# A change to a kernel

A Trainium2 kernel in Tile. Each change is traced through the code before it is run; then its result is given, and at the end why.

## The inputs

From the reference program:

~~~python
D_MODEL = 1024
BATCH = 1
SEQ = 1024
DEPTH = 2
PLE_DIM = 256
EPS = 1e-6
MLA_HEADS = 4
MLA_Q_RANK = 384
MLA_KV_RANK = 256
MLA_NOPE = 128
MLA_ROPE = 64
MLA_V = 128
MLA_WIDTH = MLA_HEADS * MLA_V
ROPE_THETA = 10000.0
Q_BLOCK = 128
GLA_HEADS = 4
GLA_DK = 64
GLA_DV = 128
GLA_WIDTH = GLA_HEADS * GLA_DV
GLA_GATE_RANK = 16
GLA_TAU = 16.0
GLA_CHUNK = 64
D_MIX = MLA_WIDTH + GLA_WIDTH
IN_SPLITS = (
    MLA_Q_RANK,
    MLA_KV_RANK,
    MLA_ROPE,
    MLA_WIDTH,
    GLA_HEADS * GLA_DK,
    GLA_HEADS * GLA_DK,
    GLA_WIDTH,
    GLA_GATE_RANK,
    GLA_GATE_RANK,
    GLA_WIDTH,
)
D_IN = sum(IN_SPLITS)
kernel_name = "hymba_mla_gla_bidir_encoder"
_drawn_inputs = setup_inputs
def setup_inputs(seed: int = 0) -> dict:
    key = jax.random.key(seed)
    ks = jax.random.split(key, 24)
    nrm = lambda k, shape, fan_in: jax.random.normal(k, shape, jnp.float32) * fan_in ** -0.5
    gain = lambda k, shape: 1.0 + 0.02 * jax.random.normal(k, shape, jnp.float32)
    L = DEPTH
    x = jax.random.normal(ks[0], (BATCH, SEQ, D_MODEL), jnp.float32)
    p = jax.random.normal(ks[1], (DEPTH, BATCH, SEQ, PLE_DIM), jnp.float32)
    offs = jax.random.randint(ks[2], (BATCH, 1), 0, 1024, dtype=jnp.int32)
    positions = offs + jnp.arange(SEQ, dtype=jnp.int32)[None, :]
    return {
        "x": x,
        "p": p,
        "positions": positions,
        "ln_mix": gain(ks[3], (L, D_MODEL)),
        "w_in": nrm(ks[4], (L, D_MODEL, D_IN), D_MODEL),
        "mla_q_norm": gain(ks[5], (L, MLA_Q_RANK)),
        "w_uq": nrm(ks[6], (L, MLA_Q_RANK, MLA_HEADS * (MLA_NOPE + MLA_ROPE)), MLA_Q_RANK),
        "mla_kv_norm": gain(ks[7], (L, MLA_KV_RANK)),
        "w_ukv": nrm(ks[8], (L, MLA_KV_RANK, MLA_HEADS * (MLA_NOPE + MLA_V)), MLA_KV_RANK),
        "gla_w_gate_fwd": nrm(ks[9], (L, GLA_GATE_RANK, GLA_HEADS * GLA_DK), GLA_GATE_RANK),
        "gla_b_gate_fwd": 0.1 * jax.random.normal(ks[10], (L, GLA_HEADS * GLA_DK), jnp.float32),
        "gla_w_gate_bwd": nrm(ks[11], (L, GLA_GATE_RANK, GLA_HEADS * GLA_DK), GLA_GATE_RANK),
        "gla_b_gate_bwd": 0.1 * jax.random.normal(ks[12], (L, GLA_HEADS * GLA_DK), jnp.float32),
        "gla_out_norm": gain(ks[13], (L, GLA_DV)),
        "w_out": nrm(ks[14], (L, D_MIX, D_MODEL), D_MIX),
        "ple_norm": gain(ks[15], (L, D_MODEL)),
        "w_ple_gate": nrm(ks[16], (L, D_MODEL, D_MODEL), D_MODEL),
        "w_ple_proj": nrm(ks[17], (L, PLE_DIM, D_MODEL), PLE_DIM),
        "final_norm": gain(ks[18], (D_MODEL,)),
    }
def setup_inputs(seed=0):
    import zlib
    import numpy as np
    out = dict(_drawn_inputs(seed))
    spreads = {}
    factors = {'ln_mix': 2.869,
     'mla_q_norm': 8.0,
     'mla_kv_norm': 8.0,
     'gla_b_gate_fwd': 3.733,
     'gla_b_gate_bwd': 3.884,
     'gla_out_norm': 5.47,
     'ple_norm': 195.749,
     'final_norm': 24.372}
    for name, (base, spread) in spreads.items():
        noise = np.random.default_rng([zlib.crc32(name.encode()), seed]).standard_normal(out[name].shape)
        drawn = base * np.exp(spread * noise) if base else spread * noise
        out[name] = __import__('jax').numpy.asarray(drawn.astype(out[name].dtype))
    for name, factor in factors.items():
        out[name] = (out[name] * factor).astype(out[name].dtype)
    return out
~~~

## The kernel

This version passes the check below. Parts that the changes do not touch are left out, as marked.

~~~python
from contextlib import ExitStack
import numpy as np
import concourse.bass as bass
import concourse.tile as tile
from concourse import mybir
from concourse._compat import with_exitstack
from concourse.masks import make_identity
F32 = mybir.dt.float32
F32R = mybir.dt.float32r
I32 = mybir.dt.int32
U32 = mybir.dt.uint32
AF = mybir.ActivationFunctionType
ALU = mybir.AluOpType
AX = mybir.AxisListType
PSUM = bass.MemoryType.PSUM
P = 128
S = 1024
D = 1024
DEPTH = 2
HC = 512
EPS = 1e-6
NH = 4
CH = 64
NCH = S // CH
TAU = 16.0
SCALE = 192.0 ** -0.5
T_SMALL, T_GQ, T_GK, T_GV, T_CKV, T_CQ, T_GG, T_GA = 0, 1, 3, 5, 9, 11, 14, 18
N_IN = 22
V_LN, V_QN, V_KVN, V_ON, V_PN, V_BG, V_LAYER = 0, 8, 11, 13, 14, 22, 26
V_FIN = DEPTH * V_LAYER
V_INV = V_FIN + 8
NV = V_INV + 1
@with_exitstack
def hybrid_encoder(ctx: ExitStack, tc: tile.TileContext, xT, pT, pos, vecs, w_in, wq, wk, wv,
# ... lines 35 to 37 left out
    cp = ctx.enter_context(tc.tile_pool(name="const", bufs=1))
    wp = ctx.enter_context(tc.tile_pool(name="wp", bufs=2))
    mp = ctx.enter_context(tc.tile_pool(name="mp", bufs=10))
    sp = ctx.enter_context(tc.tile_pool(name="sp", bufs=3))
    pp = ctx.enter_context(tc.tile_pool(name="pp", bufs=2, space=PSUM))
    def dram(shape, name):
        return tc.dram_tile(shape, F32, name=name)
    ident = cp.tile([P, P], F32, name="ident")
    make_identity(nc, ident)
    ones = cp.tile([P, 1], F32, name="ones")
    nc.vector.memset(ones, 1.0)
    ones_r = cp.tile([P, P], F32R, name="ones_r")
    nc.vector.memset(ones_r.bitcast(F32), 1.0)
    mask_f = cp.tile([P, P], F32, name="mask_f")
    mask_b = cp.tile([P, P], F32, name="mask_b")
# ... lines 53 to 58 left out
    vec = cp.tile([P, NV], F32, name="vec")
    nc.sync.dma_start(vec, vecs)
    def bank2(tag="mm"):
        return pp.tile([P, 2, HC], F32, tag=tag, name="ps")
    def flat(t):
        return t.rearrange("p a b -> p (a b)")
    def st(shape=(P, S), dt=F32, name="st"):
        return sp.tile(list(shape), dt, tag="st", name=name)
    def mt(dt=F32, shape=(P, S), name="mt"):
        return mp.tile(list(shape), dt, tag="m", name=name)
    def dump(name, ap):
        if name in dbg:
            nc.sync.dma_start(dbg[name], ap)
    def split(hi, lo, src):
        nc.scalar.activation(hi, src, AF.Copy)
        nc.vector.tensor_tensor(lo, src, hi.bitcast(F32), op=ALU.subtract)
    def split_gain(hi, lo, src, g):
        nc.scalar.activation(hi, src, AF.Copy, scale=g)
        nc.vector.scalar_tensor_tensor(lo, src, g, hi.bitcast(F32), op0=ALU.mult, op1=ALU.subtract)
    def load_split(src, n):
        raw = wp.tile([P, HC], F32, tag="wr", name="wr", bufs=2)
        hi = wp.tile([P, HC], F32R, tag="wh", name="wh", bufs=3)
        lo = wp.tile([P, HC], F32R, tag="wl", name="wl", bufs=3)
        nc.sync.dma_start(raw[:, :n], src)
        split(hi[:, :n], lo[:, :n], raw[:, :n])
        return hi, lo
    def load_w8(src):
        ops = []
        for half in range(2):
            hi, lo = load_split(src[:, half * HC:(half + 1) * HC], HC)
            ops += [(hi[:, k * P:(k + 1) * P], lo[:, k * P:(k + 1) * P]) for k in range(4)]
        return ops
    def mm3(ps, ws, xs):
        n = len(ws)
        for i, ((wh, wl), (xh, xl)) in enumerate(zip(ws, xs)):
            for j, (a, b) in enumerate(((wh, xh), (wl, xh), (wh, xl))):
                for c in range(2):
                    nc.tensor.matmul(ps[:, c, :], lhsT=a, rhs=b[:, c * HC:(c + 1) * HC],
                                     start=(i == 0 and j == 0), stop=(i == n - 1 and j == 2))
    def rstd(acc, width):
        hi, lo = st(dt=F32R, name="sqh"), st(dt=F32R, name="sql")
        split(hi, lo, acc)
        ps = bank2("aux")
        for c in range(2):
            for n, part in enumerate((hi, lo)):
                nc.tensor.matmul(ps[:, c, :], lhsT=ones_r, rhs=part[:, c * HC:(c + 1) * HC],
                                 start=(n == 0), stop=(n == 1))
        r = sp.tile([P, S], F32, tag="rs", name="rs", bufs=2)
        nc.vector.transpose(r, flat(ps))
        a = cp.tile([P, 32], F32, tag="nwa", name="nwa", bufs=2)
        y = cp.tile([P, 32], F32, tag="nwy", name="nwy", bufs=2)
        t = cp.tile([P, 32], F32, tag="nwt", name="nwt", bufs=2)
        nc.vector.tensor_scalar(a, r.rearrange("p (b i) -> p b i", i=32)[:, :, 0], 1.0 / width, EPS,
                                op0=ALU.mult, op1=ALU.add)
        nc.vector.tensor_scalar(y.bitcast(I32), a.bitcast(I32), 1, None, op0=ALU.arith_shift_right)
        nc.vector.tensor_scalar(y.bitcast(I32), y.bitcast(I32), -1.0, float(0x5F3759DF),
                                op0=ALU.mult, op1=ALU.add)
        for _ in range(3):
            nc.vector.tensor_tensor(t, y, y, op=ALU.mult)
            nc.vector.tensor_tensor(t, t, a, op=ALU.mult)
            nc.vector.tensor_scalar(t, t, -0.5, 1.5, op0=ALU.mult, op1=ALU.add)
            nc.vector.tensor_tensor(y, y, t, op=ALU.mult)
        nc.vector.transpose(r, y.unsqueeze(2).to_broadcast((P, 32, 32)))
        return r
    class SquareSum:
        def __init__(self):
            self.acc = None
        def add(self, t):
            if self.acc is None:
                self.acc = sp.tile([P, S], F32, tag="rs", name="acc", bufs=2)
                nc.scalar.activation(self.acc, t, AF.Square)
            else:
                q = st(name="sq")
                nc.scalar.activation(q, t, AF.Square)
                nc.gpsimd.tensor_tensor(self.acc, self.acc, q, op=ALU.add)
    projd = [dram([8, P, S], f"projd{i}") for i in range(DEPTH)]
    h1d = dram([8, P, S], "h1d")
    cosd = dram([P, S], "cosd")
    sind = dram([P, S], "sind")
    def region(name, side):
        cm = tc.tile_pool(name=name, bufs=1, side=side)
        return cm, cm.__enter__()
    LEFT, RIGHT = "left", "right"
    cmX, px = region("x0", LEFT)
    xs = []
    sq = SquareSum()
    for k in range(8):
        raw = st(name="xraw")
        nc.sync.dma_start(raw, xT[k])
        hi = px.tile([P, S], F32R, name=f"x0h{k}")
        lo = px.tile([P, S], F32R, name=f"x0l{k}")
        split_gain(hi, lo, raw, vec[:, V_LN + k:V_LN + k + 1])
        sq.add(raw)
        xs.append((hi, lo))
    cm0, p0 = region("p0", RIGHT)
    posi = p0.tile([P, S], I32, name="posi")
    nc.gpsimd.dma_start(posi, pos.to_broadcast((P, S)))
    ang = p0.tile([P, S], F32, name="ang")
    nc.vector.tensor_copy(ang, posi)
    nc.vector.tensor_scalar(ang, ang, vec[:, V_INV:V_INV + 1], None, op0=ALU.mult)
    MAGIC = 12582912.0
    TWO_PI = 2.0 * np.pi
    C1 = 6.28125
    C2 = float(np.float32(np.round((TWO_PI - C1) * 2 ** 20) / 2 ** 20))
    C3 = float(np.float32(TWO_PI - C1 - C2))
    for dst, quarter in ((sind, 0.0), (cosd, 0.25)):
        kk = p0.tile([P, S], F32, tag="kk", name="kk", bufs=2)
        r = p0.tile([P, S], F32, tag="rr", name="rr", bufs=2)
        nc.vector.tensor_scalar(kk, ang, 1.0 / TWO_PI, quarter, op0=ALU.mult, op1=ALU.add)
        nc.vector.tensor_scalar(kk, kk, MAGIC, None, op0=ALU.add)
        nc.vector.tensor_scalar(kk, kk, -MAGIC, None, op0=ALU.add)
        nc.vector.scalar_tensor_tensor(r, kk, -C1, ang, op0=ALU.mult, op1=ALU.add)
        nc.vector.scalar_tensor_tensor(r, kk, -C2, r, op0=ALU.mult, op1=ALU.add)
        nc.vector.scalar_tensor_tensor(r, kk, -C3, r, op0=ALU.mult, op1=ALU.add)
        if quarter:
            nc.vector.tensor_scalar(r, r, float(np.pi / 2), None, op0=ALU.add)
        nc.vector.tensor_scalar(r, r, 3.1415925, -3.1415925, op0=ALU.min, op1=ALU.max)
        nc.scalar.activation(r, r, AF.Sin)
        nc.sync.dma_start(dst, r)
    for i in range(DEPTH):
        ps_ops = []
        for k in range(2):
            raw = p0.tile([P, S], F32, tag="praw", name="praw", bufs=2)
            nc.sync.dma_start(raw, pT[i, k])
            hi = p0.tile([P, S], F32R, tag="ph", name="ph", bufs=4)
            lo = p0.tile([P, S], F32R, tag="pl", name="pl", bufs=4)
            split(hi, lo, raw)
            ps_ops.append((hi, lo))
        for g in range(4):
            hi, lo = load_split(w_proj[i, g], HC)
            for c in range(2):
                ps = bank2()
                mm3(ps, [(hi[:, (k * 2 + c) * P:(k * 2 + c + 1) * P],
                          lo[:, (k * 2 + c) * P:(k * 2 + c + 1) * P]) for k in range(2)], ps_ops)
                o = st(name="po")
                nc.scalar.activation(o, flat(ps), AF.Copy)
                nc.sync.dma_start(projd[i][g * 2 + c], o)
    cm0.__exit__(None, None, None)
    for L in range(DEPTH):
        vb = L * V_LAYER
        sideA, sideB = (LEFT, RIGHT) if L % 2 == 0 else (RIGHT, LEFT)
        def gv(off, j):
            return vec[:, vb + off + j:vb + off + j + 1]
        gqd, gkd = dram([2 * P, S], f"gqd{L}"), dram([2 * P, S], f"gkd{L}")
        ggd, gad = dram([4, P, S], f"ggd{L}"), dram([4, P, S], f"gad{L}")
        ygd = dram([4, P, S], f"ygd{L}")
        qd = dram([NH, 2, 2, P, HC], f"qd{L}")
        r_x = rstd(sq.acc, D)
        cmG, pg = region(f"g{L}", sideB)
        lr = pg.tile([32, S], F32, name="lr")
        ab = pg.tile([P, S], F32, name="ab")
        nc.gpsimd.memset(ab, 0.0)
        def in_tile(t):
            ps = bank2()
            mm3(ps, load_w8(w_in[L, t]), xs)
            return ps
        def in_small():
            ps = in_tile(T_SMALL)
            nc.vector.tensor_tensor(lr, flat(ps)[0:32], r_x[0:32], op=ALU.mult)
            kr = st(name="kr")
            nc.vector.tensor_tensor(kr[64:128], flat(ps)[64:128], r_x[64:128], op=ALU.mult)
            krd = dram([64, S], f"krd{L}")
            nc.sync.dma_start(krd, kr[64:128])
            return krd
        def in_qk(t, j, dst, scale):
            ps = in_tile(t + j)
            o = st(name="gqk")
            nc.vector.scalar_tensor_tensor(o, flat(ps), scale, r_x, op0=ALU.mult, op1=ALU.mult)
            nc.sync.dma_start(dst[j * P:(j + 1) * P], o)
        def in_v(h):
            ps = in_tile(T_GV + h)
            o = st(name="gvT")
            nc.vector.tensor_tensor(o, flat(ps), r_x, op=ALU.mult)
            pt = bank2("aux")
            fp = flat(pt)
            for b in range(8):
                nc.tensor.transpose(out=fp[:, b * P:(b + 1) * P], in_=o[:, b * P:(b + 1) * P], identity=ident)
            v = pg.tile([P, 8, P], F32, tag="v", name="gv", bufs=2)
            nc.scalar.activation(v.rearrange("p a b -> p (a b)"), fp, AF.Copy)
            return v
        def in_gate(t, j, dst):
            ps = in_tile(t + j)
            o = st(name="gate")
            nc.vector.tensor_tensor(o, flat(ps), r_x, op=ALU.mult)
            nc.scalar.activation(o, o, AF.Silu)
            nc.sync.dma_start(dst[j], o)
        def gla_head(h, v):
            def gt(name):
                return pg.tile([P, S], F32, tag="g", name=name, bufs=6)
            wzt = pg.tile([32, P], F32, tag="wz", name="wzt", bufs=1)
            nc.sync.dma_start(wzt, wz[L, h])
            q2 = pg.tile([P, S], F32, tag="q2", name="q2", bufs=1)
            k2 = pg.tile([P, S], F32, tag="k2", name="k2", bufs=1)
            for t2, src in ((q2, gqd), (k2, gkd)):
                for half in range(2):
                    nc.sync.dma_start(t2[half * CH:(half + 1) * CH], src[h * CH:(h + 1) * CH])
            ps = bank2("aux")
            for c in range(2):
                nc.tensor.matmul(ps[:, c, :], lhsT=wzt, rhs=lr[:, c * HC:(c + 1) * HC], start=True, stop=True)
            z, a = gt("z"), gt("a")
            bg = gv(V_BG, h)
            nc.scalar.activation(z, flat(ps), AF.Identity, bias=bg)
            nc.scalar.activation(a, flat(ps), AF.Abs, bias=bg)
            nc.scalar.activation(a, a, AF.Exp, scale=-1.0)
            nc.scalar.activation(a, a, AF.Ln, bias=1.0)
            nc.vector.scalar_tensor_tensor(z, z, 0.0, a, op0=ALU.min, op1=ALU.subtract)
            b = gt("b")
            nc.vector.tensor_tensor_scan(b[0:CH], rmask[0:CH], z[0:CH], 0.0, op0=ALU.mult, op1=ALU.add)
            nc.vector.tensor_tensor_scan(b[CH:P, ::-1], rmask[CH:P], z[CH:P, ::-1], 0.0, op0=ALU.mult, op1=ALU.add)
            b3 = b.rearrange("p (n c) -> p n c", c=CH)
            ref = pg.tile([P, NCH], F32, tag="ref", name="ref", bufs=2)
            last = pg.tile([P, NCH], F32, tag="last", name="last", bufs=2)
            for rows, ri, li in ((slice(0, CH), CH // 2 - 1, CH - 1), (slice(CH, P), CH // 2, 0)):
                nc.vector.tensor_copy(ref[rows], b3[rows, :, ri])
                nc.vector.tensor_copy(last[rows], b3[rows, :, li])
            d = gt("d")
            nc.vector.tensor_tensor(d.rearrange("p (n c) -> p n c", c=CH), b3,
                                    ref.unsqueeze(2).to_broadcast((P, NCH, CH)), op=ALU.subtract)
            nc.vector.tensor_tensor(ref, last, ref, op=ALU.subtract)
            nc.scalar.activation(ref, ref, AF.Exp, scale=1.0 / TAU)
            nc.scalar.activation(last, last, AF.Exp, scale=1.0 / TAU)
            beta, alpha = ref, last
            qi = gt("qi")
            nc.scalar.activation(qi, d, AF.Exp, scale=1.0 / TAU)
            nc.scalar.activation(d, d, AF.Exp, scale=-1.0 / TAU)
            nc.scalar.activation(b, b, AF.Exp, scale=1.0 / TAU)
            nc.vector.tensor_tensor(d, d, k2, op=ALU.mult)
            nc.vector.tensor_tensor(qi, qi, q2, op=ALU.mult)
            nc.gpsimd.tensor_tensor(b, b, q2, op=ALU.mult)
            ki, qb = d, b
            pt = bank2("aux")
            fp = flat(pt)
            for t in range(8):
                nc.tensor.transpose(out=fp[:, t * P:(t + 1) * P], in_=ki[:, t * P:(t + 1) * P], identity=ident)
            kT = pg.tile([P, 8, P], F32, tag="kT", name="kT")
            nc.scalar.activation(kT.rearrange("p a b -> p (a b)"), fp, AF.Copy)
            at = gt("at")
            nc.gpsimd.memset(at, 0.0)
            blocks = [(at, slice(0, CH), mask_f, flat(bank2("aux"))), (ab, slice(CH, P), mask_b, flat(bank2("aux")))]
            for t in range(8):
                c = slice(t * P, (t + 1) * P)
                for acc, rows, mask, fa in blocks:
                    nc.tensor.matmul(fa[:, c], lhsT=ki[rows, c], rhs=qi[rows, c], start=True, stop=True)
            for acc, rows, mask, fa in blocks:
                nc.vector.copy_predicated(acc.rearrange("p (n c) -> p n c", c=P),
                                          mask.bitcast(U32).unsqueeze(1).to_broadcast((P, 8, P)),
                                          fa.rearrange("p (n c) -> p n c", c=P))
            nc.gpsimd.tensor_tensor(at, at, ab, op=ALU.add)
            sT = pg.tile([P, NCH, P], F32, tag="sT", name="sT")
            nc.gpsimd.memset(sT[0:CH, 0, :], 0.0)
            nc.gpsimd.memset(sT[CH:P, NCH - 1, :], 0.0)
            for half in range(2):
                pu = bank2("aux")
                ups = [pu[:, j % 2, (j // 2) * P:(j // 2 + 1) * P] for j in range(8)]
                for j in range(8):
                    c = half * 8 + j
                    rows = slice((c % 2) * CH, (c % 2) * CH + CH)
                    nc.tensor.matmul(ups[j], lhsT=kT[rows, c // 2, :], rhs=v[rows, c // 2, :],
                                     start=True, stop=True)
                for j in range(8):
                    c = half * 8 + j
                    if c < NCH - 1:
                        nc.scalar.activation(sT[0:CH, c + 1, :], ups[j][0:CH], AF.Copy,
                                             scale=beta[0:CH, c:c + 1])
                    if c > 0:
                        nc.scalar.activation(sT[CH:P, c - 1, :], ups[j][CH:P], AF.Copy,
                                             scale=beta[CH:P, c:c + 1])
            for c in range(1, NCH - 1):
                nc.vector.scalar_tensor_tensor(sT[0:CH, c + 1, :], sT[0:CH, c, :], alpha[0:CH, c:c + 1],
                                               sT[0:CH, c + 1, :], op0=ALU.mult, op1=ALU.add)
                e = NCH - 1 - c
                nc.vector.scalar_tensor_tensor(sT[CH:P, e - 1, :], sT[CH:P, e, :], alpha[CH:P, e:e + 1],
                                               sT[CH:P, e - 1, :], op0=ALU.mult, op1=ALU.add)
            po = bank2("aux")
            fo = flat(po)
            for t in range(8):
                c = slice(t * P, (t + 1) * P)
                nc.tensor.matmul(fo[:, c], lhsT=v[:, t, :], rhs=at[:, c], start=True, stop=False)
                for j in range(2):
                    n = 2 * t + j
                    cc = slice(n * CH, (n + 1) * CH)
                    nc.tensor.matmul(fo[:, cc], lhsT=sT[:, n, :], rhs=qb[:, cc], start=False, stop=(j == 1))
            o = gt("o")
            nc.scalar.activation(o, fo, AF.Copy)
            s2 = SquareSum()
            s2.add(o)
            r = rstd(s2.acc, P)
            nc.vector.scalar_tensor_tensor(o, o, gv(V_ON, 0), r, op0=ALU.mult, op1=ALU.mult)
            gg = st(name="gg")
            nc.sync.dma_start(gg, ggd[h])
            nc.vector.tensor_tensor(o, o, gg, op=ALU.mult)
            nc.sync.dma_start(ygd[h], o)
        rmask = pg.tile([P, S], mybir.dt.bfloat16, name="rmask")
        nc.gpsimd.memset(rmask, 1.0)
        nc.gpsimd.memset(rmask.rearrange("p (n c) -> p n c", c=CH)[:, :, 0:1], 0.0)
        krd = in_small()
        for j in range(4):
            in_gate(T_GG, j, ggd)
        for j in range(2):
            in_qk(T_GQ, j, gqd, 64.0 ** -0.5)
            in_qk(T_GK, j, gkd, 1.0)
            for h in (2 * j, 2 * j + 1):
                gla_head(h, in_v(h))
        def latent(t0, n, off, width):
            raws = []
            s2 = SquareSum()
            for j in range(n):
                ps = in_tile(t0 + j)
                o = st(name="craw") if j == n - 1 else mt(name="craw")
                nc.vector.tensor_tensor(o, flat(ps), r_x, op=ALU.mult)
                s2.add(o)
                raws.append(o)
            r = rstd(s2.acc, width)
            res = []
            for j in range(n):
                nc.vector.scalar_tensor_tensor(raws[j], raws[j], gv(off, j), r, op0=ALU.mult, op1=ALU.mult)
                hi, lo = mt(F32R, name="ch"), mt(F32R, name="cl")
                split(hi, lo, raws[j])
                res.append((hi, lo))
            return res
        ckv = latent(T_CKV, 2, V_KVN, 256)
        cq = latent(T_CQ, 3, V_QN, 384)
# ... lines 381 to 384 left out
        def sl(dt=F32, shape=(P, S), name="s"):
            return p1.tile(list(shape), dt, tag="s", name=name, bufs=8)
# ... lines 387 to 395 left out
        qs = [p1.tile([P, S], F32R, tag="qs", name=f"qs{h}", bufs=4) for h in range(NH)]
# ... lines 397 to 418 left out
        def qtile(name):
            return p2.tile([P, HC], F32R, tag=name, name=name, bufs=3)
# ... lines 421 to 434 left out
        ym = [p1.tile([P, S], F32, tag="ym", name=f"ym{h}", bufs=4) for h in range(NH)]
        def make_k(h):
            hi, lo = load_split(wk[L, h], 2 * P)
            ps = bank2()
            mm3(ps, [(hi[:, k * P:(k + 1) * P], lo[:, k * P:(k + 1) * P]) for k in range(2)], ckv)
            kh = p2.tile([P, S], F32R, tag="kh", name="kh", bufs=2)
            kll = p2.tile([P, S], F32R, tag="kl", name="kll", bufs=2)
            split(kh, kll, flat(ps))
            return kh, kll
        def make_v(pair):
            hi, lo = load_split(wv[L, pair], 4 * P)
            vs = []
            for j in range(2):
                vs.append((p2.tile([P, 8, P], F32R, tag="vh", name="vh", bufs=2),
                           p2.tile([P, 8, P], F32R, tag="vl", name="vl", bufs=2)))
            for half in range(2):
# ... lines 451 to 461 left out
                for j in range(2):
                    src = ps[:, :, j * P:(j + 1) * P]
                    ts = slice(half * 4, half * 4 + 4)
                    split(vs[j][0][:, ts, :], vs[j][1][:, ts, :], src)
            return vs
        def unit(h, c, kk, vv):
            kh, kll = kk
            vh, vl = vv
            cs = slice(c * HC, (c + 1) * HC)
            qh, ql = qtile("qh"), qtile("ql")
            for part, t in ((0, qh), (1, ql)):
                nc.sync.dma_start(t.bitcast(F32), qd[h, c, part])
            ss = []
            for pc in range(4):
                ps = bank2("aux")
                for j in range(2):
                    kt = slice((2 * pc + j) * P, (2 * pc + j + 1) * P)
                    ops = ((kh[:, kt], qh), (kll[:, kt], qh), (kh[:, kt], ql),
                           (ks[:, kt], qs[h][:, cs]), (kl[0:64, kt], qs[h][0:64, cs]))
                    for n, (a, b) in enumerate(ops):
                        nc.tensor.matmul(ps[:, j, :], lhsT=a, rhs=b, start=(n == 0), stop=(n == len(ops) - 1))
                s = sl(name="sc")
                nc.scalar.activation(s, flat(ps), AF.Copy)
                ss.append(s)
            m = mt(name="mx")
            nc.vector.tensor_tensor(m, ss[0], ss[1], op=ALU.max)
            nc.vector.tensor_tensor(m, m, ss[2], op=ALU.max)
            nc.vector.tensor_tensor(m, m, ss[3], op=ALU.max)
            nc.vector.tensor_tensor(m[:, :HC], m[:, :HC], m[:, HC:], op=ALU.max)
            nc.vector.transpose(m[:, HC:], m[:, :HC])
            rq = p2.tile([P, 16], F32, tag="rq", name="rq", bufs=2)
            nc.vector.tensor_reduce(rq, m[:, HC:].rearrange("p (b i) -> p b i", i=32), axis=AX.X, op=ALU.max)
            r4 = p2.tile([32, 4, 16], F32, tag="r4", name="r4", bufs=2)
            for a in range(4):
                nc.vector.tensor_copy(r4[:, a, :], rq[a * 32:(a + 1) * 32])
            nc.vector.tensor_reduce(rq[0:32], r4.rearrange("p a b -> p b a"), axis=AX.X, op=ALU.max)
            for a in range(1, 4):
                nc.vector.tensor_copy(rq[a * 32:(a + 1) * 32], rq[0:32])
            nc.vector.transpose(m[:, :HC], rq.unsqueeze(2).to_broadcast((P, 16, 32)))
            mb = m[:, :HC].unsqueeze(1).to_broadcast((P, 2, HC))
            po = bank2()
            acc = None
            for pc in range(4):
                s = ss[pc]
                s3 = s.rearrange("p (a b) -> p a b", b=HC)
                eng = nc.gpsimd if pc == 3 else nc.vector
                eng.tensor_tensor(s3, s3, mb, op=ALU.subtract)
                nc.scalar.activation(s, s, AF.Exp, scale=SCALE)
                ph = p2.tile([P, 2, HC], F32R, tag="ph", name="ph", bufs=2)
                pl = p2.tile([P, 2, HC], F32R, tag="pl", name="pl", bufs=2)
                nc.scalar.activation(flat(ph), s, AF.Copy)
                nc.vector.tensor_tensor(flat(pl), s, flat(ph).bitcast(F32), op=ALU.subtract)
                if acc is None:
                    acc = mt(name="rsum")
                    nc.gpsimd.tensor_tensor(acc[:, :HC], s[:, :HC], s[:, HC:], op=ALU.add)
                else:
                    nc.gpsimd.tensor_tensor(acc[:, :HC], acc[:, :HC], s[:, :HC], op=ALU.add)
                    nc.gpsimd.tensor_tensor(acc[:, :HC], acc[:, :HC], s[:, HC:], op=ALU.add)
                for j in range(2):
                    kt = 2 * pc + j
                    for n, (a, b) in enumerate(((vh, ph), (vl, ph), (vh, pl))):
                        nc.tensor.matmul(po[:, 0, :], lhsT=a[:, kt, :], rhs=b[:, j, :],
                                         start=(kt == 0 and n == 0), stop=(kt == 7 and n == 2))
            for j in range(4):
                nc.tensor.matmul(po[:, 1, j:j + 1], lhsT=acc[:, j * P:(j + 1) * P], rhs=ones, start=True, stop=True)
            inv = p2.tile([P, 4], F32, tag="inv", name="inv", bufs=2)
            nc.vector.reciprocal(inv, po[:, 1, 0:4])
            for j in range(4):
                nc.tensor.transpose(out=po[:, 1, j * P:(j + 1) * P], in_=inv[:, j:j + 1].to_broadcast((P, P)),
                                    identity=ident)
            g = p2.tile([P, HC], F32, tag="ga", name="ga", bufs=2)
            nc.sync.dma_start(g, gad[h, :, cs])
            rl = acc[:, HC:]
            nc.scalar.activation(rl, po[:, 1, :], AF.Copy)
# ... lines 536 to 544 left out
        cmY, py = region(f"y{L}", sideB)
        ys = [None] * 8
        for j in range(4):
            raw = st(name="yraw")
            nc.sync.dma_start(raw, ygd[j])
            hi, lo = py.tile([P, S], F32R, name=f"yh{4 + j}"), py.tile([P, S], F32R, name=f"yl{4 + j}")
            split(hi, lo, raw)
            ys[4 + j] = (hi, lo)
        for j in range(4):
            hi, lo = py.tile([P, S], F32R, name=f"yh{j}"), py.tile([P, S], F32R, name=f"yl{j}")
# ... lines 555 to 561 left out
        for t in range(8):
# ... lines 563 to 569 left out
            hi, lo = ph_.tile([P, S], F32R, name=f"hh{t}"), ph_.tile([P, S], F32R, name=f"hl{t}")
# ... lines 571 to 581 left out
        for t in range(8):
# ... lines 583 to 592 left out
            if not last_layer:
                nc.sync.dma_start(h1d[t], hs[t])
                hi, lo = px.tile([P, S], F32R, name=f"xh{t}"), px.tile([P, S], F32R, name=f"xl{t}")
# ... lines 596 to 604 left out
def lay_out(x, p, positions, ln_mix, w_in, mla_q_norm, w_uq, mla_kv_norm, w_ukv, gla_w_gate_fwd,
            gla_b_gate_fwd, gla_w_gate_bwd, gla_b_gate_bwd, gla_out_norm, w_out, ple_norm,
            w_ple_gate, w_ple_proj, final_norm):
    A = lambda a: np.asarray(a)
# ... lines 609 to 612 left out
    pT = np.ascontiguousarray(p[:, 0].transpose(0, 2, 1)).reshape(DEPTH, 2, P, S)
    pos = A(positions).reshape(1, S).astype(np.int32)
    def tiles(w, n):
        k, c = w.shape[0] // P, w.shape[1] // n
        return w.reshape(k, P, n, c).transpose(2, 1, 0, 3).reshape(n, P, k * c)
# ... lines 618 to 658 left out
    vecs[:, V_INV] = np.tile(inv, 4)
    return dict(xT=xT, pT=pT, pos=pos, vecs=vecs, w_in=w_in_t, wq=wq_t, wk=wk_t, wv=wv_t, wz=wz,
                w_out=wo_t, w_gate=wg_t, w_proj=wp_t)
def kernel(**inputs):
# ... lines 663 to 666 left out
    args = {k[3:]: nc.dram_tensor(k, v.shape, mybir.dt.from_np(v.dtype), kind="ExternalInput").ap()
            for k, v in arrays.items()}
    out = nc.dram_tensor("out_0", (8, P, S), F32, kind="ExternalOutput").ap()
# ... lines 670 to 675 left out
~~~

## The check

Each version is built for the chip and then run in the instruction-level simulator with its race detector on. The run must end, and the outputs must be finite and agree with the reference within bounds. A version can fail by a data race, a semaphore race, a deadlock, NaN or inf, wrong values, a read of memory that it has not written, or a refusal by the build. The simulator fills memory that was never written with NaN and refuses most reads of bytes that still belong to an earlier tile. Tile gives a tile its slot at its first write; tiles of one tag take their slots in the order in which the code first writes them, while other ready work may be reordered; a deadlock over slots is found when the kernel is built.

## Change 1, to the kernel above

~~~diff
--- before.py
+++ after.py
@@ -95,20 +95,23 @@
                 for c in range(2):
                     nc.tensor.matmul(ps[:, c, :], lhsT=a, rhs=b[:, c * HC:(c + 1) * HC],
                                      start=(i == 0 and j == 0), stop=(i == n - 1 and j == 2))
-    def rstd(acc, width):
-        hi, lo = st(dt=F32R, name="sqh"), st(dt=F32R, name="sql")
-        split(hi, lo, acc)
-        ps = bank2("aux")
-        for c in range(2):
-            for n, part in enumerate((hi, lo)):
-                nc.tensor.matmul(ps[:, c, :], lhsT=ones_r, rhs=part[:, c * HC:(c + 1) * HC],
-                                 start=(n == 0), stop=(n == 1))
-        r = sp.tile([P, S], F32, tag="rs", name="rs", bufs=2)
-        nc.vector.transpose(r, flat(ps))
-        a = cp.tile([P, 32], F32, tag="nwa", name="nwa", bufs=2)
-        y = cp.tile([P, 32], F32, tag="nwy", name="nwy", bufs=2)
-        t = cp.tile([P, 32], F32, tag="nwt", name="nwt", bufs=2)
-        nc.vector.tensor_scalar(a, r.rearrange("p (b i) -> p b i", i=32)[:, :, 0], 1.0 / width, EPS,
+    def rs(dt=F32, name="rs"):
+        return sp.tile([P, S], dt, tag="rs", name=name, bufs=2)
+    def rstd(acc, width, n=S, tmp=st, res=rs):
+        hi, lo = tmp(dt=F32R, name="sqh"), tmp(dt=F32R, name="sql")
+        split(hi[:, :n], lo[:, :n], acc)
+        ps = flat(bank2("aux"))
+        for c in range(0, n, HC):
+            w = slice(c, min(c + HC, n))
+            for i, part in enumerate((hi, lo)):
+                nc.tensor.matmul(ps[:, w], lhsT=ones_r, rhs=part[:, w], start=(i == 0), stop=(i == 1))
+        r = res(name="rstd")
+        nb = n // 32
+        nc.vector.transpose(r[:, :n], ps[:, :n])
+        a = cp.tile([P, 32], F32, tag="nwa", name="nwa", bufs=2)[:, :nb]
+        y = cp.tile([P, 32], F32, tag="nwy", name="nwy", bufs=2)[:, :nb]
+        t = cp.tile([P, 32], F32, tag="nwt", name="nwt", bufs=2)[:, :nb]
+        nc.vector.tensor_scalar(a, r[:, :n].rearrange("p (b i) -> p b i", i=32)[:, :, 0], 1.0 / width, EPS,
                                 op0=ALU.mult, op1=ALU.add)
         nc.vector.tensor_scalar(y.bitcast(I32), a.bitcast(I32), 1, None, op0=ALU.arith_shift_right)
         nc.vector.tensor_scalar(y.bitcast(I32), y.bitcast(I32), -1.0, float(0x5F3759DF),
@@ -118,14 +121,14 @@
             nc.vector.tensor_tensor(t, t, a, op=ALU.mult)
             nc.vector.tensor_scalar(t, t, -0.5, 1.5, op0=ALU.mult, op1=ALU.add)
             nc.vector.tensor_tensor(y, y, t, op=ALU.mult)
-        nc.vector.transpose(r, y.unsqueeze(2).to_broadcast((P, 32, 32)))
+        nc.vector.transpose(r[:, :n], y.unsqueeze(2).to_broadcast((P, nb, 32)))
         return r
     class SquareSum:
         def __init__(self):
             self.acc = None
         def add(self, t):
             if self.acc is None:
-                self.acc = sp.tile([P, S], F32, tag="rs", name="acc", bufs=2)
+                self.acc = rs(name="acc")
                 nc.scalar.activation(self.acc, t, AF.Square)
             else:
                 q = st(name="sq")
@@ -139,6 +142,48 @@
         cm = tc.tile_pool(name=name, bufs=1, side=side)
         return cm, cm.__enter__()
     LEFT, RIGHT = "left", "right"
+    def ple_projection(i):
+        ops = []
+        for k in range(2):
+            raw = st(name="praw")
+            nc.sync.dma_start(raw, pT[i, k])
+            hi, lo = mt(F32R, name="ph"), mt(F32R, name="pl")
+            split(hi, lo, raw)
+            ops.append((hi, lo))
+        for g in range(4):
+            hi, lo = load_split(w_proj[i, g], HC)
+            for c in range(2):
+                ps = bank2()
+                mm3(ps, [(hi[:, (k * 2 + c) * P:(k * 2 + c + 1) * P],
+                          lo[:, (k * 2 + c) * P:(k * 2 + c + 1) * P]) for k in range(2)], ops)
+                o = st(name="po")
+                nc.scalar.activation(o, flat(ps), AF.Copy)
+                nc.sync.dma_start(projd[i][g * 2 + c], o)
+    def rotary_tables():
+        posi = mt(I32, name="posi")
+        nc.gpsimd.dma_start(posi, pos.to_broadcast((P, S)))
+        ang = mt(name="ang")
+        nc.vector.tensor_copy(ang, posi)
+        nc.vector.tensor_scalar(ang, ang, vec[:, V_INV:V_INV + 1], None, op0=ALU.mult)
+        MAGIC = 12582912.0
+        TWO_PI = 2.0 * np.pi
+        C1 = 6.28125
+        C2 = float(np.float32(np.round((TWO_PI - C1) * 2 ** 20) / 2 ** 20))
+        C3 = float(np.float32(TWO_PI - C1 - C2))
+        for dst, quarter in ((sind, 0.0), (cosd, 0.25)):
+            kk, r = mt(name="kk"), mt(name="rr")
+            nc.vector.tensor_scalar(kk, ang, 1.0 / TWO_PI, quarter, op0=ALU.mult, op1=ALU.add)
+            nc.vector.tensor_scalar(kk, kk, MAGIC, None, op0=ALU.add)
+            nc.vector.tensor_scalar(kk, kk, -MAGIC, None, op0=ALU.add)
+            nc.vector.scalar_tensor_tensor(r, kk, -C1, ang, op0=ALU.mult, op1=ALU.add)
+            nc.vector.scalar_tensor_tensor(r, kk, -C2, r, op0=ALU.mult, op1=ALU.add)
+            nc.vector.scalar_tensor_tensor(r, kk, -C3, r, op0=ALU.mult, op1=ALU.add)
+            if quarter:
+                nc.vector.tensor_scalar(r, r, float(np.pi / 2), None, op0=ALU.add)
+            nc.vector.tensor_scalar(r, r, 3.1415925, -3.1415925, op0=ALU.min, op1=ALU.max)
+            nc.scalar.activation(r, r, AF.Sin)
+            nc.sync.dma_start(dst, r)
+    ple_projection(0)
     cmX, px = region("x0", LEFT)
     xs = []
     sq = SquareSum()
@@ -150,50 +195,6 @@
         split_gain(hi, lo, raw, vec[:, V_LN + k:V_LN + k + 1])
         sq.add(raw)
         xs.append((hi, lo))
-    cm0, p0 = region("p0", RIGHT)
-    posi = p0.tile([P, S], I32, name="posi")
-    nc.gpsimd.dma_start(posi, pos.to_broadcast((P, S)))
-    ang = p0.tile([P, S], F32, name="ang")
-    nc.vector.tensor_copy(ang, posi)
-    nc.vector.tensor_scalar(ang, ang, vec[:, V_INV:V_INV + 1], None, op0=ALU.mult)
-    MAGIC = 12582912.0
-    TWO_PI = 2.0 * np.pi
-    C1 = 6.28125
-    C2 = float(np.float32(np.round((TWO_PI - C1) * 2 ** 20) / 2 ** 20))
-    C3 = float(np.float32(TWO_PI - C1 - C2))
-    for dst, quarter in ((sind, 0.0), (cosd, 0.25)):
-        kk = p0.tile([P, S], F32, tag="kk", name="kk", bufs=2)
-        r = p0.tile([P, S], F32, tag="rr", name="rr", bufs=2)
-        nc.vector.tensor_scalar(kk, ang, 1.0 / TWO_PI, quarter, op0=ALU.mult, op1=ALU.add)
-        nc.vector.tensor_scalar(kk, kk, MAGIC, None, op0=ALU.add)
-        nc.vector.tensor_scalar(kk, kk, -MAGIC, None, op0=ALU.add)
-        nc.vector.scalar_tensor_tensor(r, kk, -C1, ang, op0=ALU.mult, op1=ALU.add)
-        nc.vector.scalar_tensor_tensor(r, kk, -C2, r, op0=ALU.mult, op1=ALU.add)
-        nc.vector.scalar_tensor_tensor(r, kk, -C3, r, op0=ALU.mult, op1=ALU.add)
-        if quarter:
-            nc.vector.tensor_scalar(r, r, float(np.pi / 2), None, op0=ALU.add)
-        nc.vector.tensor_scalar(r, r, 3.1415925, -3.1415925, op0=ALU.min, op1=ALU.max)
-        nc.scalar.activation(r, r, AF.Sin)
-        nc.sync.dma_start(dst, r)
-    for i in range(DEPTH):
-        ps_ops = []
-        for k in range(2):
-            raw = p0.tile([P, S], F32, tag="praw", name="praw", bufs=2)
-            nc.sync.dma_start(raw, pT[i, k])
-            hi = p0.tile([P, S], F32R, tag="ph", name="ph", bufs=4)
-            lo = p0.tile([P, S], F32R, tag="pl", name="pl", bufs=4)
-            split(hi, lo, raw)
-            ps_ops.append((hi, lo))
-        for g in range(4):
-            hi, lo = load_split(w_proj[i, g], HC)
-            for c in range(2):
-                ps = bank2()
-                mm3(ps, [(hi[:, (k * 2 + c) * P:(k * 2 + c + 1) * P],
-                          lo[:, (k * 2 + c) * P:(k * 2 + c + 1) * P]) for k in range(2)], ps_ops)
-                o = st(name="po")
-                nc.scalar.activation(o, flat(ps), AF.Copy)
-                nc.sync.dma_start(projd[i][g * 2 + c], o)
-    cm0.__exit__(None, None, None)
     for L in range(DEPTH):
         vb = L * V_LAYER
         sideA, sideB = (LEFT, RIGHT) if L % 2 == 0 else (RIGHT, LEFT)
@@ -204,6 +205,8 @@
         ygd = dram([4, P, S], f"ygd{L}")
         qd = dram([NH, 2, 2, P, HC], f"qd{L}")
         r_x = rstd(sq.acc, D)
+        if L > 0:
+            ple_projection(L)
         cmG, pg = region(f"g{L}", sideB)
         lr = pg.tile([32, S], F32, name="lr")
         ab = pg.tile([P, S], F32, name="ab")
@@ -243,8 +246,8 @@
             nc.scalar.activation(o, o, AF.Silu)
             nc.sync.dma_start(dst[j], o)
         def gla_head(h, v):
-            def gt(name):
-                return pg.tile([P, S], F32, tag="g", name=name, bufs=6)
+            def gt(name, dt=F32):
+                return pg.tile([P, S], dt, tag="g", name=name, bufs=6)
             wzt = pg.tile([32, P], F32, tag="wz", name="wzt", bufs=1)
             nc.sync.dma_start(wzt, wz[L, h])
             q2 = pg.tile([P, S], F32, tag="q2", name="q2", bufs=1)
@@ -286,10 +289,12 @@
             nc.vector.tensor_tensor(qi, qi, q2, op=ALU.mult)
             nc.gpsimd.tensor_tensor(b, b, q2, op=ALU.mult)
             ki, qb = d, b
+            nc.gpsimd.tensor_tensor(k2.rearrange("p (n c) -> p n c", c=CH), ki.rearrange("p (n c) -> p n c", c=CH),
+                                    beta.unsqueeze(2).to_broadcast((P, NCH, CH)), op=ALU.mult)
             pt = bank2("aux")
             fp = flat(pt)
             for t in range(8):
-                nc.tensor.transpose(out=fp[:, t * P:(t + 1) * P], in_=ki[:, t * P:(t + 1) * P], identity=ident)
+                nc.tensor.transpose(out=fp[:, t * P:(t + 1) * P], in_=k2[:, t * P:(t + 1) * P], identity=ident)
             kT = pg.tile([P, 8, P], F32, tag="kT", name="kT")
             nc.scalar.activation(kT.rearrange("p a b -> p (a b)"), fp, AF.Copy)
             at = gt("at")
@@ -309,20 +314,22 @@
             nc.gpsimd.memset(sT[CH:P, NCH - 1, :], 0.0)
             for half in range(2):
                 pu = bank2("aux")
-                ups = [pu[:, j % 2, (j // 2) * P:(j // 2 + 1) * P] for j in range(8)]
                 for j in range(8):
                     c = half * 8 + j
                     rows = slice((c % 2) * CH, (c % 2) * CH + CH)
-                    nc.tensor.matmul(ups[j], lhsT=kT[rows, c // 2, :], rhs=v[rows, c // 2, :],
-                                     start=True, stop=True)
-                for j in range(8):
-                    c = half * 8 + j
-                    if c < NCH - 1:
-                        nc.scalar.activation(sT[0:CH, c + 1, :], ups[j][0:CH], AF.Copy,
-                                             scale=beta[0:CH, c:c + 1])
-                    if c > 0:
-                        nc.scalar.activation(sT[CH:P, c - 1, :], ups[j][CH:P], AF.Copy,
-                                             scale=beta[CH:P, c:c + 1])
+                    nc.tensor.matmul(pu[:, j % 2, (j // 2) * P:(j // 2 + 1) * P], lhsT=kT[rows, c // 2, :],
+                                     rhs=v[rows, c // 2, :], start=True, stop=True)
+                u4 = pu.rearrange("p b (n c) -> p n b c", c=P)
+                if half == 0:
+                    nc.scalar.activation(sT[0:CH, 1:9, :].rearrange("p (n b) c -> p n b c", b=2), u4[0:CH], AF.Copy)
+                    nc.scalar.activation(sT[CH:P, 0, :], u4[CH:P, 0, 1, :], AF.Copy)
+                    nc.scalar.activation(sT[CH:P, 1:7, :].rearrange("p (n b) c -> p n b c", b=2),
+                                         u4[CH:P, 1:4], AF.Copy)
+                else:
+                    nc.scalar.activation(sT[CH:P, 7:15, :].rearrange("p (n b) c -> p n b c", b=2), u4[CH:P], AF.Copy)
+                    nc.scalar.activation(sT[0:CH, 9:15, :].rearrange("p (n b) c -> p n b c", b=2),
+                                         u4[0:CH, 0:3], AF.Copy)
+                    nc.scalar.activation(sT[0:CH, 15, :], u4[0:CH, 3, 0, :], AF.Copy)
             for c in range(1, NCH - 1):
                 nc.vector.scalar_tensor_tensor(sT[0:CH, c + 1, :], sT[0:CH, c, :], alpha[0:CH, c:c + 1],
                                                sT[0:CH, c + 1, :], op0=ALU.mult, op1=ALU.add)
@@ -338,27 +345,30 @@
                     n = 2 * t + j
                     cc = slice(n * CH, (n + 1) * CH)
                     nc.tensor.matmul(fo[:, cc], lhsT=sT[:, n, :], rhs=qb[:, cc], start=False, stop=(j == 1))
-            o = gt("o")
+            o, o2 = gt("o"), gt("o2")
             nc.scalar.activation(o, fo, AF.Copy)
-            s2 = SquareSum()
-            s2.add(o)
-            r = rstd(s2.acc, P)
+            nc.scalar.activation(o2, fo, AF.Square)
+            r = rstd(o2, P, tmp=gt, res=gt)
             nc.vector.scalar_tensor_tensor(o, o, gv(V_ON, 0), r, op0=ALU.mult, op1=ALU.mult)
-            gg = st(name="gg")
-            nc.sync.dma_start(gg, ggd[h])
-            nc.vector.tensor_tensor(o, o, gg, op=ALU.mult)
-            nc.sync.dma_start(ygd[h], o)
+            def finish():
+                gg = gt("gg")
+                nc.sync.dma_start(gg, ggd[h])
+                nc.gpsimd.tensor_tensor(o, o, gg, op=ALU.mult)
+                nc.sync.dma_start(ygd[h], o)
+            return finish
         rmask = pg.tile([P, S], mybir.dt.bfloat16, name="rmask")
         nc.gpsimd.memset(rmask, 1.0)
         nc.gpsimd.memset(rmask.rearrange("p (n c) -> p n c", c=CH)[:, :, 0:1], 0.0)
         krd = in_small()
-        for j in range(4):
-            in_gate(T_GG, j, ggd)
+        if L == 0:
+            rotary_tables()
         for j in range(2):
             in_qk(T_GQ, j, gqd, 64.0 ** -0.5)
             in_qk(T_GK, j, gkd, 1.0)
             for h in (2 * j, 2 * j + 1):
-                gla_head(h, in_v(h))
+                finish = gla_head(h, in_v(h))
+                in_gate(T_GG, h, ggd)
+                finish()
         def latent(t0, n, off, width):
             raws = []
             s2 = SquareSum()
@@ -480,7 +490,7 @@
                            (ks[:, kt], qs[h][:, cs]), (kl[0:64, kt], qs[h][0:64, cs]))
                     for n, (a, b) in enumerate(ops):
                         nc.tensor.matmul(ps[:, j, :], lhsT=a, rhs=b, start=(n == 0), stop=(n == len(ops) - 1))
-                s = sl(name="sc")
+                s = st(name="sc") if pc == 3 else sl(name="sc")
                 nc.scalar.activation(s, flat(ps), AF.Copy)
                 ss.append(s)
             m = mt(name="mx")
@@ -500,19 +510,19 @@
             nc.vector.transpose(m[:, :HC], rq.unsqueeze(2).to_broadcast((P, 16, 32)))
             mb = m[:, :HC].unsqueeze(1).to_broadcast((P, 2, HC))
             po = bank2()
-            acc = None
+            for pc in (3, 0, 1, 2):
+                s3 = ss[pc].rearrange("p (a b) -> p a b", b=HC)
+                eng = nc.gpsimd if pc == 3 else nc.vector
+                eng.tensor_tensor(s3, s3, mb, op=ALU.subtract)
+            acc = mt(name="rsum")
             for pc in range(4):
                 s = ss[pc]
-                s3 = s.rearrange("p (a b) -> p a b", b=HC)
-                eng = nc.gpsimd if pc == 3 else nc.vector
-                eng.tensor_tensor(s3, s3, mb, op=ALU.subtract)
                 nc.scalar.activation(s, s, AF.Exp, scale=SCALE)
                 ph = p2.tile([P, 2, HC], F32R, tag="ph", name="ph", bufs=2)
                 pl = p2.tile([P, 2, HC], F32R, tag="pl", name="pl", bufs=2)
                 nc.scalar.activation(flat(ph), s, AF.Copy)
                 nc.vector.tensor_tensor(flat(pl), s, flat(ph).bitcast(F32), op=ALU.subtract)
-                if acc is None:
-                    acc = mt(name="rsum")
+                if pc == 0:
                     nc.gpsimd.tensor_tensor(acc[:, :HC], s[:, :HC], s[:, HC:], op=ALU.add)
                 else:
                     nc.gpsimd.tensor_tensor(acc[:, :HC], acc[:, :HC], s[:, :HC], op=ALU.add)
~~~

### Trace

1. The hunks in order:
   - `rstd` gains `n`, `tmp` and `res`, and flattens its PSUM tile. `rs` names the tag "rs" helper, and `SquareSum` uses it.
   - `ple_projection` and `rotary_tables` become functions on tags "st" and "m", and region p0 goes. Projection 0 runs before x0, and projection 1 after `r_x` of L=1.
   - `gt` takes a dtype. `k2` is overwritten with `ki*beta` and transposed.
   - The sT copies become six.
   - The head norm uses `gt` tiles, and `finish` comes after `in_gate`.
   - The rotary tables come after `in_small`.
   - In `unit`, the fourth score tile is an "st" tile, the subtractions come first and `acc` is allocated up front.

2. `rstd` with n=1024: c takes 0 and 512, so w is 0:512 and 512:1024, one 2 KiB bank each. Each bank gets hi with start, then lo with stop. This is one group per bank. `a`, `y` and `t` become full-width slices, whose bitcast and unsqueeze are view operations. The inner loop variable is `i`, so `n` survives for the later slices. The values are the old ones.

3. `rs(name="acc")` and `res(name="rstd")` match the signature `rs(dt, name)`, and `gt(name, dt)` accepts both `tmp(dt=F32R, name="sqh")` and `res(name="rstd")`. Tag "rs" has 2 slots. `r_x` holds one, and in `latent` `s2.acc` takes the other until `split` has read it; its `rstd` result follows. The heads no longer use this tag, so pressure falls.

4. `ple_projection(0)`: "st" carries praw and po, and "m" carries 4 of 10. PSUM uses "mm", and the weights use one wh/wl pair per g out of 3. mm3 pairs k=0,1 with slices (k*2+c)*P, as in the deleted block. `projd[0]` is written in full for tiles 0..7. For L=1 the call sits before cmG opens. Could "m" still be full from layer 0? The printed tail of the layer stores `hs[t]` and writes xh/xl into `px`. Its other lines are left out, but a tile whose last reader is already in program order frees without help from the new code.

5. `rotary_tables`: posi, ang, kk, rr, kk, rr take 6 of 10 "m" slots. At that point in L=0 only the finished projection tiles used "m". `vec` is loaded long before. `cosd` and `sind` are written in the first layer before `latent`. Their readers are in left-out lines; the names outside the diff context place them after the latents, and Tile tracks DRAM tiles. Layer 1 reuses the same tables.

6. Does scaling before the transpose mean the same thing? Before, `ups[j]` had dk on partitions and was scaled by `beta[p, c]`. Now column s of row p of `ki` is multiplied by `beta[p, s//64]`, transposed, and contracted over the 64 tokens of chunk c, where beta is constant. The result is algebraically equal. `ref` has had its Exp by then. `k2` was last read by `d*k2` on VectorE, and the GpSimd overwrite is a tracked WAR. The next head's DMA into `k2` (bufs=1) waits on the transposes. All GpSimd operands are in SBUF. The attention blocks still read `ki`, which is unchanged.

7. The state copies. u4[p, n, b, c] = pu[p, b, n*128+c], and j = 2n+b.
   - half 0 forward: sT 1..8 takes j 0..7, i.e. c+1.
   - half 0 backward: sT[0] takes u4[0,1], j=1; sT 1..6 takes n 1..3, j 2..7, i.e. c-1.
   - half 1 backward: c 8..15 lands in 7..14.
   - half 1 forward: c 8..13 lands in 9..14, and u4[3,0] is c=14, landing in 15.
   
   With the memsets of sT[0:64,0] and sT[64:128,15], every block has a writer before the recurrence. Source shapes [64,4,2,128] and [64,3,2,128] equal the destinations, with three free dims. Later dims never step a partition. ScalarE reading PSUM across two banks is what `flat(ps)` already does.

8. Could row tiles collide in PSUM? Even c uses rows 0:64 and odd c rows 64:128, and the bank is j % 2, equal to c % 2 because half*8 is even. Each row tile keeps its own bank, so the collision that the PSUM page of the Trainium skill describes for two row tiles in one bank does not arise. Each start is a closed group on its own columns, so cleared bits harm nothing.

9. Tag "g", 6 slots, per head: z, a, b, d, qi, at. z and a die before `at` is needed. Then o, o2, sqh, sql, rstd and gg are written. o and o2 take the places of z and a; sqh needs one more. Is anything blocking it? `b` and `at` end with the `fo` matmuls, and `ki` and `qi` ended at the block matmuls, none of which waits on sqh. gg is the sixth of the group, so all six fit even if none is freed. The next head's z is first written after gg in code, and needs o2, sqh or sql, whose readers are done. The deferral holds only `o`. No cycle over slots forms.

10. `o2` is Square of `fo`, the same numbers as Square of `o`. `fo` holds one "aux" slot until both copies end, and `rstd` takes the other. `in_gate(T_GG, h, ggd)` writes ggd[h] before `finish` reads ggd[h]; h=0..3 covers all four. `in_gate` takes "mm" and "st", neither held by the head. `finish` closes over `o` and `h` of its own call. GpSimd multiplies SBUF tiles only.

11. `unit`: ss[0..2] are "sl" and ss[3] is "st". Both release inside the unit after the last exp, copy, subtract and sum. "st" has 3 slots, and no other "st" tile is printed between ss[3]'s write and its reads; lines 536 to 544 are left out but follow those reads. The subtraction loop touches all four once, before any Exp. `mb` is a view of `m`, while `acc` is another "m" tile: with ckv's 4 tiles the count stays as before. `acc[:, :HC]` is first written at pc == 0, then added to for 1..3. The `po` matmul order is unchanged, kt=0 starting and kt=7 stopping.

12. Space: p0 disappears, pg keeps its tags and sizes, and "st", "m" and "rs" keep their slot counts. SBUF does not grow. F32R tiles share 4-byte slots with F32 in "g", as "st" and "m" already allow, and each is written as F32R before the matmul.

13. Weighing: no printed line gives a fault. The riskiest new access is the strided `u4` read into sT, closed by `pu.rearrange("p b (n c) -> p n b c", c=P)`, whose index arithmetic matches every chunk. The next is tag "g", closed by its six late tiles fitting six slots. The forecast is that it passes, with the remaining risk in left-out lines and slot timing.

Verdict before the run: it passes the check (chance of passing: 87 in 100).

### Result

The version passed the check.

## Why change 1 passed

A near version produced NaN or inf:

~~~text
NonfiniteError: ggd0_338 has 131072 nan elements, 100%
~~~

From that version to this one:

~~~diff
--- before.py
+++ after.py
@@ -351,8 +351,10 @@
             r = rstd(o2, P, tmp=gt, res=gt)
             nc.vector.scalar_tensor_tensor(o, o, gv(V_ON, 0), r, op0=ALU.mult, op1=ALU.mult)
-            gg = gt("gg")
-            nc.sync.dma_start(gg, ggd[h])
-            nc.gpsimd.tensor_tensor(o, o, gg, op=ALU.mult)
-            nc.sync.dma_start(ygd[h], o)
+            def finish():
+                gg = gt("gg")
+                nc.sync.dma_start(gg, ggd[h])
+                nc.gpsimd.tensor_tensor(o, o, gg, op=ALU.mult)
+                nc.sync.dma_start(ygd[h], o)
+            return finish
         rmask = pg.tile([P, S], mybir.dt.bfloat16, name="rmask")
         nc.gpsimd.memset(rmask, 1.0)
@@ -365,6 +367,7 @@
             in_qk(T_GK, j, gkd, 1.0)
             for h in (2 * j, 2 * j + 1):
-                gla_head(h, in_v(h))
+                finish = gla_head(h, in_v(h))
                 in_gate(T_GG, h, ggd)
+                finish()
         def latent(t0, n, off, width):
             raws = []
~~~

The place where this could most easily have broken is the gate. The change drops the loop that ran `in_gate(T_GG, j, ggd)` for all four tiles ahead of every head, so each `ggd[h]` is now written only after its head's body is traced.

The load therefore has to stand behind that call. `finish()` comes after `in_gate(T_GG, h, ggd)`, and it alone issues `nc.sync.dma_start(gg, ggd[h])`.

In the near version the same load sits inside `gla_head`, one call before `in_gate` of the same h. At h = 0 the load is traced with no earlier write of `ggd[0]`. Tile orders a read behind the writes traced before it, so the load fetches unwritten DRAM. The message names `ggd0` with 131072 NaN elements, 100%, which is 128 × 1024, exactly one gate tile of layer 0.

The rule of order comes from the code and Tile's dependency tracking; the NaN fill is the simulator's.

Two other risks close by index. `u4` puts j = 2n + b into the same sT blocks as the old copies, and `beta` is constant over the 64 tokens that each update contracts.

On a chip. No chip run of this version is shown, and a pass in the simulator leaves that open.

The trace in hindsight. The forecast was right. Step 10 decided it: "`in_gate(T_GG, h, ggd)` writes ggd[h] before `finish` reads ggd[h]", for h = 0..3. Step 13 ranked the `u4` read as the riskiest access and left this one out, though the near run failed on it. Step 4 (tag "m" at the start of layer 1), step 5 (the readers of `cosd` and `sind`) and step 11 (what follows the fourth score tile) rested partly on left-out lines. The pass settles these doubts for the checker, together with the slot order of tag "g" in step 9.

To carry over. When a change moves the producer of a DRAM scratch tile from a loop ahead of its consumers into the consumers' loop, find for the first trip the call that writes that index and confirm that it is traced before the load. A load inside a helper called earlier reads memory that nobody has written.
